# Start-up order of the first two input-projection chunks: x transposes on PE, activation splits on Scalar and Vector, half-chunk weight splits

A Trainium2 kernel in raw Bass, reviewed for correctness before it was run.

## The reference

~~~python
import jax, jax.numpy as jnp
from jax import lax
import numpy as np
D_MODEL = 2048
BATCH = 1
SEQ = 256
DEPTH = 1
CHUNK = 64
D_PLE = 256
FOX_HEAD_DIM = 64
FOX_WIDTH = D_MODEL // 2
FOX_HEADS = FOX_WIDTH // FOX_HEAD_DIM
Q_BLOCK = 128
SSD_HEAD_DIM = 64
SSD_WIDTH = D_MODEL // 2
SSD_HEADS = SSD_WIDTH // SSD_HEAD_DIM
SSD_GROUPS = 2
SSD_STATE = 128
SSD_CONV = 4
SSD_CONV_DIM = SSD_WIDTH + 2 * SSD_GROUPS * SSD_STATE
MIX_WIDTH = FOX_WIDTH + SSD_WIDTH
IN_SPLITS = [
    FOX_WIDTH,
    FOX_WIDTH,
    FOX_WIDTH,
    FOX_HEADS,
    SSD_WIDTH,
    SSD_GROUPS * SSD_STATE,
    SSD_GROUPS * SSD_STATE,
    SSD_WIDTH,
    SSD_HEADS,
]
IN_COLS = int(sum(IN_SPLITS))
D_FF = 5632
FFN_CONV = 3
EPS = 1e-6
kernel_name = "hybrid_fox_ssd_convffn_ple"
def rmsnorm(u, w):
    uf = u.astype(jnp.float32)
    y = uf * lax.rsqrt(jnp.mean(uf * uf, axis=-1, keepdims=True) + EPS)
    return (y * w.astype(jnp.float32)).astype(u.dtype)
def causal_dwconv(u, w, b):
    K = w.shape[0]
    S = u.shape[1]
    up = jnp.pad(u, ((0, 0), (K - 1, 0), (0, 0)))
    return sum(up[:, k:k + S] * w[k] for k in range(K)) + b
def fox_attention(q, k, v, f_logit, b_f):
    Bsz, S, _ = q.shape
    H, Dh = FOX_HEADS, FOX_HEAD_DIM
    scale = Dh ** -0.5
    qh = q.reshape(Bsz, S, H, Dh).transpose(0, 2, 1, 3).astype(jnp.float32)
    kh = k.reshape(Bsz, S, H, Dh).transpose(0, 2, 1, 3).astype(jnp.float32)
    vh = v.reshape(Bsz, S, H, Dh).transpose(0, 2, 1, 3).astype(jnp.float32)
    log_f = jax.nn.log_sigmoid(f_logit.astype(jnp.float32) + b_f.astype(jnp.float32))
    c = jnp.cumsum(log_f, axis=1).transpose(0, 2, 1)
    n_blk = S // Q_BLOCK
    q_blk = qh.reshape(Bsz, H, n_blk, Q_BLOCK, Dh).transpose(2, 0, 1, 3, 4)
    c_blk = c.reshape(Bsz, H, n_blk, Q_BLOCK).transpose(2, 0, 1, 3)
    k_pos = jnp.arange(S)
    def one_block(args):
        qb, cb, i = args
        s = jnp.einsum('bhqd,bhkd->bhqk', qb, kh) * scale
        s = s + cb[..., :, None] - c[..., None, :]
        q_pos = i * Q_BLOCK + jnp.arange(Q_BLOCK)
        mask = k_pos[None, :] <= q_pos[:, None]
        s = jnp.where(mask[None, None], s, -jnp.inf)
        pr = jax.nn.softmax(s, axis=-1)
        return jnp.einsum('bhqk,bhkd->bhqd', pr, vh)
    out = lax.map(one_block, (q_blk, c_blk, jnp.arange(n_blk)))
    out = out.transpose(1, 0, 3, 2, 4).reshape(Bsz, S, H * Dh)
    return out.astype(q.dtype)
def ssd_mixer(xs, Bm, Cm, z, dt_raw, conv_w, conv_b, dt_bias, A_log, D_skip, norm_w):
    Bsz, S, _ = xs.shape
    H, P, G, N, L = SSD_HEADS, SSD_HEAD_DIM, SSD_GROUPS, SSD_STATE, CHUNK
    nc = S // L
    xbc = jnp.concatenate([xs, Bm, Cm], axis=-1)
    xbc = jax.nn.silu(causal_dwconv(xbc, conv_w, conv_b))
    xs, Bm, Cm = jnp.split(xbc, [SSD_WIDTH, SSD_WIDTH + G * N], axis=-1)
    xc = xs.astype(jnp.float32).reshape(Bsz, nc, L, H, P)
    Bc = Bm.astype(jnp.float32).reshape(Bsz, nc, L, G, N)
    Cc = Cm.astype(jnp.float32).reshape(Bsz, nc, L, G, N)
    dt = jax.nn.softplus(dt_raw.astype(jnp.float32) + dt_bias.astype(jnp.float32))
    A = -jnp.exp(A_log.astype(jnp.float32))
    dtc = dt.reshape(Bsz, nc, L, H)
    a_cum = jnp.cumsum(dtc * A, axis=2)
    rep = H // G
    Bh = jnp.repeat(Bc, rep, axis=3)
    Ch = jnp.repeat(Cc, rep, axis=3)
    causal = jnp.tril(jnp.ones((L, L), dtype=bool))
    seg = a_cum[:, :, :, None, :] - a_cum[:, :, None, :, :]
    decay = jnp.exp(jnp.where(causal[None, None, :, :, None], seg, -jnp.inf))
    CB = jnp.einsum('bclgn,bcsgn->bcgls', Cc, Bc)
    CB = jnp.repeat(CB, rep, axis=2)
    y_diag = jnp.einsum('bchls,bclsh,bcsh,bcshp->bclhp', CB, decay, dtc, xc)
    decay_to_end = jnp.exp(a_cum[:, :, -1:, :] - a_cum)
    states = jnp.einsum('bcshn,bcsh,bcsh,bcshp->bchpn', Bh, decay_to_end, dtc, xc)
    chunk_decay = jnp.exp(a_cum[:, :, -1, :])
    def step(h, inp):
        st, dec = inp
        return h * dec[..., None, None] + st, h
    h0 = jnp.zeros((Bsz, H, P, N), jnp.float32)
    _, h_prev = lax.scan(step, h0, (states.transpose(1, 0, 2, 3, 4), chunk_decay.transpose(1, 0, 2)))
    h_prev = h_prev.transpose(1, 0, 2, 3, 4)
    y_off = jnp.einsum('bclhn,bchpn,bclh->bclhp', Ch, h_prev, jnp.exp(a_cum))
    y = y_diag + y_off + D_skip.astype(jnp.float32)[:, None] * xc
    y = y.reshape(Bsz, S, H * P)
    y = y * jax.nn.silu(z.astype(jnp.float32))
    return rmsnorm(y, norm_w).astype(xs.dtype)
def setup_inputs(seed: int = 0) -> dict:
    key = jax.random.key(seed)
    ks = jax.random.split(key, 24)
    f32 = jnp.float32
    def nrm(k, shape, scale):
        return jax.random.normal(k, shape, f32) * scale
    def gain(k, shape):
        return 1.0 + 0.05 * jax.random.normal(k, shape, f32)
    dt0 = jnp.exp(jax.random.uniform(ks[8], (DEPTH, SSD_HEADS), f32,
                                     np.log(1e-3).astype(np.float32), np.log(1e-1).astype(np.float32)))
    dt_bias = dt0 + jnp.log(-jnp.expm1(-dt0))
    return {
        "x": jax.random.normal(ks[0], (BATCH, SEQ, D_MODEL), f32),
        "p": jax.random.normal(ks[1], (DEPTH, BATCH, SEQ, D_PLE), f32),
        "mix_norm_w": gain(ks[2], (DEPTH, D_MODEL)),
        "w_in": nrm(ks[3], (DEPTH, D_MODEL, IN_COLS), D_MODEL ** -0.5),
        "fox_forget_bias": jax.random.uniform(ks[4], (DEPTH, FOX_HEADS), f32, 1.0, 4.0),
        "ssd_conv_w": nrm(ks[5], (DEPTH, SSD_CONV, SSD_CONV_DIM), SSD_CONV ** -0.5),
        "ssd_conv_b": nrm(ks[6], (DEPTH, SSD_CONV_DIM), 0.02),
        "ssd_dt_bias": dt_bias,
        "ssd_A_log": jnp.log(jax.random.uniform(ks[7], (DEPTH, SSD_HEADS), f32, 1.0, 16.0)),
        "ssd_D": gain(ks[9], (DEPTH, SSD_HEADS)),
        "ssd_norm_w": gain(ks[10], (DEPTH, SSD_WIDTH)),
        "w_out": nrm(ks[11], (DEPTH, MIX_WIDTH, D_MODEL), MIX_WIDTH ** -0.5),
        "ffn_norm_w": gain(ks[12], (DEPTH, D_MODEL)),
        "w_gate_up": nrm(ks[13], (DEPTH, D_MODEL, 2 * D_FF), D_MODEL ** -0.5),
        "ffn_conv_w": nrm(ks[14], (DEPTH, FFN_CONV, D_FF), FFN_CONV ** -0.5),
        "ffn_conv_b": nrm(ks[15], (DEPTH, D_FF), 0.02),
        "w_down": nrm(ks[16], (DEPTH, D_FF, D_MODEL), D_FF ** -0.5),
        "ple_norm_w": gain(ks[17], (DEPTH, D_MODEL)),
        "w_ple_gate": nrm(ks[18], (DEPTH, D_MODEL, D_MODEL), D_MODEL ** -0.5),
        "w_ple_proj": nrm(ks[19], (DEPTH, D_PLE, D_MODEL), D_PLE ** -0.5),
        "final_norm_w": gain(ks[20], (D_MODEL,)),
    }
def reference(x, p, mix_norm_w, w_in, fox_forget_bias, ssd_conv_w, ssd_conv_b, ssd_dt_bias,
              ssd_A_log, ssd_D, ssd_norm_w, w_out, ffn_norm_w, w_gate_up, ffn_conv_w,
              ffn_conv_b, w_down, ple_norm_w, w_ple_gate, w_ple_proj, final_norm_w):
    split_idx = [int(v) for v in np.cumsum(IN_SPLITS)[:-1]]
    for i in range(DEPTH):
        h = rmsnorm(x, mix_norm_w[i])
        u = h @ w_in[i]
        q, k, v, f_logit, xs, Bm, Cm, z, dt_raw = jnp.split(u, split_idx, axis=-1)
        y_fox = fox_attention(q, k, v, f_logit, fox_forget_bias[i])
        y_ssd = ssd_mixer(xs, Bm, Cm, z, dt_raw, ssd_conv_w[i], ssd_conv_b[i], ssd_dt_bias[i],
                          ssd_A_log[i], ssd_D[i], ssd_norm_w[i])
        x = x + jnp.concatenate([y_fox, y_ssd], axis=-1) @ w_out[i]
        h = rmsnorm(x, ffn_norm_w[i])
        g, up = jnp.split(h @ w_gate_up[i], [D_FF], axis=-1)
        g = causal_dwconv(g, ffn_conv_w[i], ffn_conv_b[i])
        x = x + (jax.nn.silu(g) * up) @ w_down[i]
        h = rmsnorm(x, ple_norm_w[i])
        gate = jax.nn.sigmoid(h @ w_ple_gate[i])
        x = x + gate * (p[i] @ w_ple_proj[i])
    return rmsnorm(x, final_norm_w)
_drawn_inputs = setup_inputs
def setup_inputs(seed=0):
    import zlib
    import numpy as np
    out = dict(_drawn_inputs(seed))
    spreads = {}
    factors = {'ssd_conv_b': 3.428, 'ffn_conv_b': 6.964, 'ple_norm_w': 8.0}
    for name, (base, spread) in spreads.items():
        noise = np.random.default_rng([zlib.crc32(name.encode()), seed]).standard_normal(out[name].shape)
        drawn = base * np.exp(spread * noise) if base else spread * noise
        out[name] = __import__('jax').numpy.asarray(drawn.astype(out[name].dtype))
    for name, factor in factors.items():
        out[name] = (out[name] * factor).astype(out[name].dtype)
    return out
~~~

## The kernel before

This version failed with a data race:

~~~text
PsumBankConflict: PSUM bank conflict (core 0): Activation READ(ps) and the earlier PE WRITE(ps) both use PSUM bank 0, partitions 0-31, and nothing orders them: the earlier instruction is PE instruction #12 and engine Activation is only synchronized with PE instructions through #10. Two engines may not access one 2048-byte PSUM bank within the same 32-partition quadrant at the same time, reads included and whether or not their bytes overlap (here partitions 0-127 on PE and 0-127 on Activation): the bank is one single-ported RAM per partition and the hardware does not arbitrate. On trn2 the NEFF runs to completion and NRT reports TRAINIUM_NC_ERROR_TYPE_PSUM_COLLISION (NRT_EXEC_COMPLETED_WITH_ERR, code 1004), a colliding read can return corrupted data and a colliding Activation or DVE write is mostly dropped; measured for every pairing of a PE write, an Activation read or write and a DVE read or write in one block, clean across quadrants and across banks. Order the two with a semaphore wait, or put them on different banks. (neuron-cc's scheduler fences such pairs, in a pass concourse does not run; Tile serializes the accesses to each PSUM bank.)
Prior Instruction I-1123 :  PE Matmult out=[dt.float32@ps_set+384:[[4096, 128], [1, 128]]] in=[dt.float32@ident_set:[[128, 128], [1, 128]], dt.float32@xtok_set+2176:[[4096, 128], [1, 128]]] start_tensor_calc=True stop_tensor_calc=True is_transpose=True tile_size=(128, 128) tile_position=(0, 0)  update:S[x_turned]++1
[cut]
~~~

Parts that the change does not touch are left out, as marked.

~~~python
from contextlib import ExitStack
import concourse.bass as bass
from concourse import mybir
F32 = mybir.dt.float32
F32R = mybir.dt.float32r
BF16 = mybir.dt.bfloat16
ALU = mybir.AluOpType
ACT = mybir.ActivationFunctionType
AX_X = mybir.AxisListType.X
P = 128
EPS = 1e-6
MASKED = -1e30
RING = 4
CHUNK = 1024
COLS = 512
MT = COLS // P
HALF = COLS // 2
CONV_STEPS = 7
GATE_STEPS = 8
Z_STEPS = 3
def build(nc, x, p, mix_norm_w, w_in, fox_forget_bias, ssd_conv_w, ssd_conv_b, ssd_dt_bias, ssd_A_log,
          ssd_D, ssd_norm_w, w_out, ffn_norm_w, w_gate_up, ffn_conv_w, ffn_conv_b, w_down, ple_norm_w,
          w_ple_gate, w_ple_proj, final_norm_w, out):
    _, T, D = x.shape
    TT = T // P
    KD = D // P
    DP = p.shape[3]
    H = fox_forget_bias.shape[1]
    W = ssd_norm_w.shape[1]
    HD = W // H
    WT = W // P
    CW = ssd_conv_w.shape[2]
    GN = (CW - W) // 2
    G = GN // P
    CT = CW // P
    F = ffn_conv_w.shape[2]
    FT = F // P
    KC = ssd_conv_w.shape[1]
    KF = ffn_conv_w.shape[1]
    assert T == 256 and TT == 2 and DP == 2 * P and HD == 64 and KC == 4 and KF == 3 and G == 2
    NU = F // (2 * P)
    KU = KD // 2
# ... lines 43 to 55 left out
    SET_A, SET_B, SET_C, SET_D = (2, 3), (4, 5), (0, 1), (6, 7)
    KP = KD // 2
# ... lines 58 to 69 left out
    OUT_SETS, DOWN_SETS = (SET_B, SET_A, SET_C, SET_D), (SET_C, SET_A, SET_B, SET_D)
# ... lines 71 to 76 left out
    KDN = FT // 2
    NDN = D // COLS
    n_ple = n_down + NDN * KDN
    PROJ_AT = 6
    GATE_BANKS, PROJ_BANKS = (SET_C, SET_A), SET_B
# ... lines 82 to 88 left out
    X_PIECES = [(0, 1), (1, 2)] + [(a, a + 2) for a in range(2, KD // 2, 2)]
    X_BY_ACT = (1, 2)
# ... lines 91 to 94 left out
    with ctx:
        def sb(name, shape, dt=F32):
            return ctx.enter_context(nc.sbuf_tensor(name, shape, dt))
        def sem(name):
            return ctx.enter_context(nc.semaphore(name))
# ... lines 100 to 118 left out
        top = [0]
        def at(name, shape, dt=F32, offset=None):
            size = 4 if dt != BF16 else 2
            for n in shape[1:]:
# ... lines 123 to 128 left out
        ROWS_AHEAD = 4
# ... lines 130 to 148 left out
        w_fd = at("w_fd", [P, KD, 2 * H], offset=24 * K1)
        w_fd_parts = at("w_fd_parts", [P, KD, 4 * H], F32R, offset=26 * K1)
        ssd_rows, fox_rows = at("ssd_rows", [2 * H, 3 * P]), at("fox_rows", [2 * H, T])
        ssd_rows_dram = nc.dram_tensor("ssd_rows_dram", [H, 3 * P], F32)
        fox_rows_dram = nc.dram_tensor("fox_rows_dram", [H, T], F32)
# ... lines 154 to 166 left out
        par_rows = at("par_rows", [P, 3, P], offset=58 * K1)
        mix_rows = at("mix_rows", [KD, P], offset=60 * K1)
        scan_keep, cum = at("scan_keep", [2 * H, T], offset=64 * K1), at("cum", [2 * H, T], offset=65 * K1)
        fd_raw = at("fd_raw", [4 * H, T], offset=66 * K1)
        fdt = at("fdt", [P, 6, TT, 2 * H], offset=70 * K1)
        bias_tok, a_tok = (at(n, [P, 2 * H], offset=70 * K1 + (12 + i) * 8 * H) for i, n in enumerate(("bias_tok", "a_tok")))
        idle_in = at("idle_in", [P, COLS], BF16, offset=72 * K1)
        mixHi, mixLo = at("mixHi", [P, KD, T], F32R, 0), at("mixLo", [P, KD, T], F32R, 16 * K1)
        act_parts = at("act_parts", [P, FT, 2, T], F32R, 0)
        actHi, actLo = act_parts[:, :, 0, :], act_parts[:, :, 1, :]
# ... lines 177 to 191 left out
        ps = ctx.enter_context(nc.psum_tensor("ps", [P, 8, 512], F32))
        par_ffn, par_ple = (par[:, 0, i * KD:(i + 1) * KD] for i in range(2))
        o = 2 * KD
        par_ssdn, o = par[:, 0, o:o + WT], o + WT
        par_cb, o = par[:, 0, o:o + CT], o + CT
        par_fb = par[:, 0, o:o + FT]
        par_spans = (o + FT, KC * CT + FT, 2 * FT)
        assert max(par_spans) <= P
        par_cw = [par[:, 1, i * CT:(i + 1) * CT] for i in range(KC)]
        par_fw = [par[:, 1, KC * CT:KC * CT + FT], par[:, 2, 0:FT], par[:, 2, FT:2 * FT]]
        w_landed = [sem(f"w_landed{s}") for s in range(RING)]
        w_hi_made, w_lo_made, w_used = sem("w_hi_made"), sem("w_lo_made"), sem("w_used")
        first_landed, first_hi_made, first_lo_made = map(sem, ("first_landed", "first_hi_made", "first_lo_made"))
        gain_landed, gain_turned, gain_copied = sem("gain_landed"), sem("gain_turned"), sem("gain_copied")
        par_landed, p_landed = sem("par_landed"), sem("p_landed")
        tables_loaded, idle_in_made = sem("tables_loaded"), sem("idle_in_made")
        x_landed = [sem(f"x_landed{j}") for j in range(len(X_PIECES))]
        fd_landed, small_landed, alog_landed = sem("fd_landed"), sem("small_landed"), sem("alog_landed")
        pool_step, consts_made, masks_made = sem("pool_step"), sem("consts_made"), sem("masks_made")
        par_turned, par_copied, p_turned, p_hi_made, p_lo_made = map(
            sem, ("par_turned", "par_copied", "p_turned", "p_hi_made", "p_lo_made"))
        first_turned, x_turned, x_new = sem("first_turned"), sem("x_turned"), sem("x_new")
        h_hi_made, h_lo_made = sem("h_hi_made"), sem("h_lo_made")
        x_squared, x_summed, root_made, rms_col_made, rms_spread, rms_made = map(
            sem, ("x_squared", "x_summed", "root_made", "rms_col_made", "rms_spread", "rms_made"))
        rms_placed = sem("rms_placed")
        dve_evac = sem("dve_evac")
        part_made, part_added, qk_scaled, qk_landed, conv_first = map(
            sem, ("part_made", "part_added", "qk_scaled", "qk_landed", "conv_first"))
        conv_step, silu_made = sem("conv_step"), sem("silu_made")
        xs_turned, xdt_made, xdt_hi_made, xdt_lo_made = map(sem, ("xs_turned", "xdt_made", "xdt_hi_made", "xdt_lo_made"))
        cb_ready, cb_copied = sem("cb_ready"), sem("cb_copied")
        wfd_hi_made, wfd_lo_made, fd_ready, fd_step, fd_abs, fd_exp, a_exp = map(
            sem, ("wfd_hi_made", "wfd_lo_made", "fd_ready", "fd_step", "fd_abs", "fd_exp", "a_exp"))
        fd_copied, fd_turned, falls_made, falls_turned, cum_made, cum_turned = map(
            sem, ("fd_copied", "fd_turned", "falls_made", "falls_turned", "cum_made", "cum_turned"))
        fox_rows_made, dt_copied = sem("fox_rows_made"), sem("dt_copied")
        d_paired = sem("d_paired")
        ssd_rows_made, ssd_rows_out, falls_bounded = sem("ssd_rows_made"), sem("ssd_rows_out"), sem("falls_bounded")
        q_filled, fox_rows_out, fox_rows_landed = sem("q_filled"), sem("fox_rows_out"), sem("fox_rows_landed")
        spread_landed = [sem(f"spread_landed{s}") for s in range(ROWS_AHEAD)]
        v_hi_made, v_lo_made = sem("v_hi_made"), sem("v_lo_made")
        s_ready, max_made, prob_made, inv_made, prob_normed, prob_turned, prob_hi_made, prob_lo_made = map(
# ... lines 235 to 249 left out
        def load_chunk(sp, n, src, q=0):
            if n >= RING:
                sp.wait_ge(w_lo_made, n + RING * q - RING + 1)
            sp.dma_start(w_raw[:, n % RING, :].rearrange("p (a c) -> p a c", a=src.shape[1]), src).then_inc(w_landed[n % RING], 16)
        HALVED = 2
        w_halves = (slice(0, COLS), slice(COLS, CHUNK))
        def load_halves(sp, n):
            col = front[n][0].col
            for kk, signal in enumerate((first_landed, w_landed[n])):
                sp.dma_start(w_raw[:, n, w_halves[kk]], win_v[:, 2 * n + kk, col:col + COLS]).then_inc(signal, 16)
        def load_unit_chunk(sp, n, src, q=0):
            if n >= RING:
                sp.wait_ge(w_lo_made, n + RING * q - RING + 1)
            for a in range(2):
                sp.dma_start(w_raw[:, n % RING, a * COLS:(a + 1) * COLS].rearrange("p (b c) -> p b c", b=2),
                             src[:, a, :, :]).then_inc(w_landed[n % RING], 16)
        def landed(n, q):
            in_ffn = n_ffn <= n < n_down
            halves = min(max(n - n_ffn + RING, 0), n_down - n_ffn) // RING
            return w_landed[n % RING], 16 * (n // RING + 1 + halves + q * (2 if in_ffn else 1))
        def parts(n):
            if n_last <= n < n_last + KP - 1:
                return last_hi[:, n - n_last, :], last_lo[:, n - n_last, :]
            return w_hi[:, n % RING, :], w_lo[:, n % RING, :]
        def make_hi(act, n, q=0):
            act.wait_ge(*landed(n, q))
            if RING <= n < n_last:
                act.wait_ge(w_used, n + RING * q - RING + 1)
            elif n >= n_last + KP - 1:
                act.wait_ge(w_used, n_last)
            act.activation(parts(n)[0], w_raw[:, n % RING, :], ACT.Copy).then_inc(w_hi_made, 1)
        def make_lo(dve, n, q=0):
            dve.wait_ge(w_hi_made, n + RING * q + 1)
            hi, lo = parts(n)
            dve.tensor_tensor(lo, w_raw[:, n % RING, :], hi, ALU.subtract).then_inc(w_lo_made, 1)
        def chunk_of(g, c):
            k = CHUNK // g.cols
            return g.view[:, k * c:k * c + k, g.col:g.col + g.cols]
        def multiply_by_pass(pe, n, tiles, bank_of, hi_made, lo_made, turn=None):
            def one_pass(parts_, part):
                for i, k, m, start, stop in tiles:
# ... lines 291 to 296 left out
            pe.wait_ge(*hi_made)
            pe.wait_ge(h_hi_made, top_k + 1)
            one_pass(w_hi, 0)
            pe.wait_ge(h_lo_made, top_k + 1)
# ... lines 301 to 305 left out
        def multiply_wide(pe, n, both_of, bank_of, first, last, q=0):
            pe.wait_ge(w_lo_made, n + RING * q + 1)
            tiles = CHUNK // P
            for i in range(tiles):
# ... lines 310 to 314 left out
                mm = pe.matmul(ps[:, bank_of[m], :], hi, both.rearrange("p b t -> p (b t)"),
                               start=False, stop=last and k == tiles // len(bank_of) - 1, skip_group_check=True)
            return mm.then_inc(w_used, 1)
        def pair_tiles(first, last):
            return [(kk, m, first and kk == 0, last and kk == 1) for kk in range(2) for m in range(MT)]
        WIDE_BANKS = ((0, 1, 2, 3), (4, 5, 6, 7))
# ... lines 321 to 327 left out
        def multiply_group(pe, n, g, c, only=(0, 1)):
# ... lines 329 to 345 left out
            if n < n_last or (last and only == (1,)):
                mm.then_inc(w_used, 1)
        evacuated = {"q0": (dve_evac, 1)} | {n: (part_added, i + 1) for i, n in enumerate(wide_names)}
        evacuated |= {f"v{i}": (v_lo_made, TT * (i + 1)) for i in range(2)}
        NORM = KD // 2
# ... lines 351 to 371 left out
        LEAD = 3
        TURN_AFTER = 2
# ... lines 374 to 444 left out
        SQUARE_X_AT = (4, 6)
        SPREAD1_AT = 4
        U_IN, U_TAPS, U_SILU, U_ACT, U_HI, U_LO = LEAD, LEAD + 1, LEAD + 2, LEAD + 3, LEAD + 4, LEAD + 4
        assert U_LO < KU
        GROUP = KP + 1
        SIG_AT, MUL_AT, ADD_AT, SQUARE_AT, GAIN_AT = (GROUP - 1 + LEAD + j for j in (0, 1, 4, 5, 6))
# ... lines 451 to 457 left out
        S_BANKS = (0, 1, 7)
        TURN_BANK, SPARE_BANK = 6, 7
        X_BANKS = (0, 1, 6, 7)
        XS_BANKS = (0, 1, 6, 7)
# ... lines 462 to 530 left out
        def _(pool):
# ... lines 532 to 583 left out
            FERRIED_BEFORE = {ROWS_AHEAD: ("k0a", "k0b"), 7: ("q1a",), 10: ("q1b",), 13: ("k1a",), H: ("k1b",)}
# ... lines 585 to 615 left out
        @block.tensor
        def _(pe):
            def keep_busy(times):
                for _ in range(times):
                    pe.matmul(ps[:, 5, :], idle_in[:, 0:P], idle_in[:, :], start=True, stop=True)
            pe.wait_ge(idle_in_made, 1)
            keep_busy(6)
            pe.wait_ge(consts_made, 4)
            pe.wait_ge(gain_landed, 16)
            pe.transpose(ps[:, 4, 0:KD], mix_rows[:, :], ident[0:KD, 0:KD]).then_inc(gain_turned, 1)
            def turn_x(b):
                for j, (first, _) in enumerate(X_PIECES):
                    if b == first:
                        pe.wait_ge(x_landed[j], 16)
                if b >= len(X_BANKS):
                    pe.wait_ge(h_lo_made, 2 * (b - len(X_BANKS)) + 2)
                for kk in range(2):
                    for t in range(TT):
                        k = 2 * b + kk
                        mm = pe.transpose(ps[:, X_BANKS[b % len(X_BANKS)], kk * T + t * P:kk * T + t * P + P],
                                          xtok[:, t, k * P:(k + 1) * P], ident[:, :])
                    if b == 0 and kk == 0:
                        mm.then_inc(first_turned, 1)
                mm.then_inc(x_turned, 1)
            keep_busy(1)
            turn_x(0)
            keep_busy(2)
            def multiply_q0(c):
                g = front[c][0]
                tiles = [(i, 2 * c + kk, m, first, last) for i, (kk, m, first, last) in
                         enumerate(pair_tiles(c == 0, c == g.chunks - 1))]
                early = (1, 2, 4, 6)[c] if c < 4 else None
                if c < HALVED:
                    multiply_by_pass(pe, c, tiles[:MT], g.banks, (first_hi_made, c + 1), (first_lo_made, c + 1))
                    multiply_by_pass(pe, c, tiles[MT:], g.banks, (w_hi_made, c + 1), (w_lo_made, c + 1),
                                     lambda: turn_x(early)).then_inc(w_used, 1)
                    if c > 0:
                        turn_x(early + 1)
                    return
                multiply_by_pass(pe, c, tiles, g.banks, (w_hi_made, c + 1), (w_lo_made, c + 1),
                                 early and (lambda: turn_x(early))).then_inc(w_used, 1)
                if early:
                    turn_x(early + 1)
            def turn_par():
                pe.wait_ge(par_landed, 16 * 12)
                pe.wait_ge(h_lo_made, KD)
                for i, r in enumerate(par_spans):
                    mm = pe.transpose(ps[:, 1, i * P:i * P + r], par_rows[0:r, i, :], ident[0:r, 0:r])
                mm.then_inc(par_turned, 1)
            def turn_p():
                pe.wait_ge(p_landed, 16)
                pe.wait_ge(h_lo_made, KD)
                for kk in range(2):
                    for t in range(TT):
                        mm = pe.transpose(ps[:, 0, kk * T + t * P:kk * T + t * P + P],
                                          ptok[:, t, kk * P:(kk + 1) * P], ident[:, :])
                mm.then_inc(p_turned, 1)
            def spread_rms(norm, bank):
                pe.wait_ge(rms_col_made, norm + 1)
# ... lines 675 to 685 left out
            def turn_columns(i, banks, new):
                pe.wait_ge(x_new, new)
                for m in range(MT):
                    for t in range(TT):
                        k = MT * i + m
                        mm = pe.transpose(ps[:, banks[m // 2], m % 2 * T + t * P:m % 2 * T + (t + 1) * P],
                                          xtok[:, t, k * P:(k + 1) * P], ident[:, :])
                mm.then_inc(x_turned, 1)
            def turn_out(i):
                turn_columns(i, OUT_SETS[i], TT * (i + 1))
            def turn_down(g):
                turn_columns(g, DOWN_SETS[g], TT * (NDN + g + 1))
            def fd():
                pe.wait_ge(wfd_lo_made, 1)
                for k in range(KD):
                    pe.matmul(ps[0:4 * H, TURN_BANK, 0:T], w_fd_parts[:, k, :], hHi[:, k, :],
                              start=k == 0, stop=False, skip_group_check=True)
                    mm = pe.matmul(ps[0:2 * H, TURN_BANK, 0:T], w_fd_parts[:, k, 0:2 * H], hLo[:, k, :],
                                   start=False, stop=k == KD - 1, skip_group_check=True)
                mm.then_inc(fd_ready, 1)
            def turn_fd():
# ... lines 707 to 732 left out
            STATE_ORDER = ((probT_hi, 2 * HD, 1), (probT_lo, HD, 1), (probT_lo, HD, 0), (probT_hi, 2 * HD, 0))
            VALUE_ORDER = ((probT_hi, 2 * HD, 0), (probT_hi, 2 * HD, 1), (probT_lo, HD, 1), (probT_lo, HD, 0))
# ... lines 735 to 824 left out
            for j in range(2):
                for k in range(KU):
                    if j == 0:
                        if k == 0:
                            for name in ("o1", "o2"):
                                pe.wait_ge(*evacuated[name])
                        pe.wait_ge(h_lo_made, KD + 2 * k + 2)
                    elif k == 0:
                        pe.wait_ge(rms_made, 2)
                        pe.wait_ge(*evacuated["o3"])
                    ffn_chunk(n_ffn + j * KU + k, k, j)
                    if j == 0 and k == TURN_AFTER - 1:
                        turn_out(NDN - 1)
                    if j == 0 and k == SPREAD1_AT:
                        pe.wait_ge(*evacuated["o0"])
                        spread_placed(1, OUT_SETS[0][0])
# ... lines 841 to 846 left out
            for g in range(NDN):
                n0 = n_down + g * KDN
                def chunk(j):
# ... lines 850 to 853 left out
                    for kk, t in order:
                        a, b = (o_[:, 2 * j + kk, t * P:(t + 1) * P] for o_ in (actHi, actLo))
                        hi, lo = (w[:, n % RING, kk * COLS:(kk + 1) * COLS] for w in (w_hi, w_lo))
                        dst = ps[:, DOWN_SETS[g][t], :]
                        pe.matmul(dst, a, hi, start=first and kk == 0, stop=False)
                        pe.matmul(dst, a, lo, start=False, stop=False)
                        mm = pe.matmul(dst, b, hi, start=False, stop=last and kk == 1)
                    return mm.then_inc(w_used, 1)
                if g < 3:
                    pe.wait_ge(ffn_out, NU + g // 2)
                pe.wait_ge(ffn_lo, NU - 2 if g == 0 else NU)
                for j in range(KDN):
                    if g == 0 and j == KDN - RING:
                        pe.wait_ge(ffn_lo, NU)
                    chunk(j)
                    if g > 0 and j == TURN_AFTER - 1:
                        turn_down(g - 1)
            for n, (g, c) in enumerate(tail):
                i = n // GROUP
                if g.name[:2] == "pg" and c == 0:
                    if i < 2:
                        pe.wait_ge(*evacuated[f"dn{i}"])
                    else:
                        pe.wait_ge(ple_sig, TT * (i - 1))
                if g.name[:2] == "pp":
                    if i == 0:
                        pe.wait_ge(*evacuated["dn2"])
                    else:
                        pe.wait_ge(ple_mul, TT * i)
                if g.name == "pg0":
                    pe.wait_ge(h_lo_made, 2 * KD + 2 * c + 2)
                multiply_group(pe, n_ple + n, g, c, (0, 1) if i < NDN - 1 or g.name[:2] == "pp" else (0,))
                if n == TURN_AFTER - 1:
                    turn_down(NDN - 1)
            for n, (g, c) in enumerate(tail):
                if n >= len(tail) - GROUP and g.name[:2] == "pg":
                    multiply_group(pe, n_ple + n, g, c, (1,))
        @block.scalar
        def _(act):
            def copy(dst, src, scale=1.0):
                return act.activation(dst, src, ACT.Copy, scale=scale)
            def make_h(norm, k, gain):
                source, turn = turned_x(norm, k)
                act.wait_ge(*((first_turned, 1) if norm == 0 and k == 0 else (x_turned, turn)))
                copy(hHi[:, k, :], source, gain[:, k:k + 1]).then_inc(h_hi_made, 1)
            def square_columns(norm, i):
                for t in range(TT):
                    done_ = TT + NDN * TT * (norm - 1) + TT * i + t
                    act.wait_ge(x_new, NDN * TT * (norm - 1) + TT * i + t + 1)
                    act.wait_ge(x_squared, done_)
                    act.activation(sq[:, :, :], xtok[:, t, i * COLS:(i + 1) * COLS], ACT.Square,
                                   accum_out=x_ssq[:, norm - 1, t, i:i + 1]).then_inc(x_squared, 1)
            def root_x(norm):
                if norm == 0:
                    act.wait_ge(x_squared, TT)
                    act.wait_ge(tables_loaded, 1)
                else:
                    act.wait_ge(x_summed, norm)
                act.activation(root[:, T:T + TT], x_sum[:, norm, :], ACT.Sqrt, bias=eps[:, :], scale=1.0 / D).then_inc(root_made, 1)
            def conv_silu(u):
                act.wait_ge(conv_step, CONV_STEPS * (u + 1))
                dst = bcT[:, 2 * u:2 * u + 2, :] if u < 2 else xsT[:, 2 * (u - 2):2 * (u - 2) + 2, :]
                act.activation(dst, conv_out[:, u % 2, :, :], ACT.Silu).then_inc(silu_made, 1)
            def leave_v(g):
                act.wait_ge(w_used, done[g.name] + 1)
                half = int(g.name[1])
                heads = slice(half * H // 2, (half + 1) * H // 2)
# ... lines 921 to 927 left out
            def take_part(g):
                i = wide_names.index(g.name)
                act.wait_ge(w_used, done[g.name] + 1)
                if i >= 2:
                    act.wait_ge(*part_freed[wide_names[i - 2]])
                copy(part_of(g)[:, :, :], ps[:, g.banks[0]:g.banks[0] + 2, T:2 * T]).then_inc(part_made, 1)
            def conv_first_tap(u):
                act.wait_ge(conv_step, CONV_STEPS * u + 1)
# ... lines 936 to 941 left out
            def turn_xs(half):
                heads = slice(half * H // 2, (half + 1) * H // 2)
                for t in range(TT):
                    act.wait_ge(xdt_made, TT * half + t + 1)
                    copy(xdt_parts[:, t, heads, 0:HD],
                         xdt[:, t, half * COLS:(half + 1) * COLS].rearrange("p (h d) -> p h d", d=HD)).then_inc(xdt_hi_made, 1)
            def p_hi():
                act.wait_ge(p_turned, 1)
                copy(pHi[:, :, :], ps[:, 0, :]).then_inc(p_hi_made, 1)
            def stats0():
                p_hi()
# ... lines 953 to 965 left out
            def fox(i):
                if 2 <= i < H + 2:
                    h = i - 2
                    act.wait_ge(prob_turned, h + 1)
                    if h >= 2:
                        act.wait_ge(o_ready, h - 1)
                    copy(probT_hi[:, h % 2, :], ps[:, TURN_BANK, 0:3 * P]).then_inc(prob_hi_made, 1)
                if i >= 3:
                    h = i - 3
                    act.wait_ge(o_ready, h + 1)
                    if h >= 2:
                        act.wait_ge(y_made, h - 1)
                    copy(y_part[:, h % 2, :], ps[HD:2 * HD, s_bank(h + 1), 0:T]).then_inc(y_part_made, 1)
                if i < H:
                    h = i
# ... lines 981 to 986 left out
            def ssd(i):
                if 1 <= i < H + 1:
                    h = i - 1
                    act.wait_ge(m_made, h + 1)
                    if h >= 2:
                        act.wait_ge(yo_ready, h - 1)
                    copy(mT_hi[:, h % 2, :], mT[:, h % 2, :]).then_inc(m_hi_made, 1)
                if i >= 2:
                    h = i - 2
                    act.wait_ge(yo_ready, h + 1)
                    if h >= 2:
                        act.wait_ge(y_summed, h - 1)
                    copy(y_part[:, h % 2, :], ps[HD:2 * HD, s_bank(h), 0:T]).then_inc(yo_part_made, 1)
                if i < H:
                    h = i
# ... lines 1002 to 1012 left out
            def split_fox(b):
                act.wait_ge(y_made, H)
                copy(mixHi[:, 2 * b:2 * b + 2, :], y_foxT[:, 2 * b:2 * b + 2, :]).then_inc(mix_hi_made, 1)
            def gate_norm():
                act.wait_ge(y_sums_made, 1)
                act.activation(root[:, 0:T], ps[:, SPARE_BANK, 0:T], ACT.Sqrt, bias=eps[:, :], scale=1.0 / W).then_inc(y_root_made, 1)
            def split_ssd(b):
                act.wait_ge(y_normed, 2 * b + 2)
                copy(mixHi[:, WT + 2 * b:WT + 2 * b + 2, :], xsT[:, 2 * b:2 * b + 2, :]).then_inc(mix_hi_made, 1)
            def leave_out(i):
                square_columns(1, i)
            def turn_out(i):
                for k in range(MT * i, MT * (i + 1)):
                    make_h(1, k, par_ffn)
            def leave_down(g):
                square_columns(2, g)
            def turn_down(g):
                for k in range(MT * g, MT * (g + 1)):
                    make_h(2, k, par_ple)
            steps = dict(take_part=take_part, conv_first=conv_first_tap, leave_v=leave_v, leave_z=leave_z, stats0=stats0, fd=fd, fox=fox, ssd=ssd, turn_xs=turn_xs,
                         conv_silu=conv_silu, split_fox=split_fox, gate_norm=gate_norm, split_ssd=split_ssd, leave_out=leave_out, turn_out=turn_out)
            act.dma_start(mix_rows[:, :], mix_norm_w[0].rearrange("(r p) -> r p", p=P)).then_inc(gain_landed, 16)
            x_v = x[0].rearrange("(t p) n -> p t n", p=P)
            for j in X_BY_ACT:
                cols = slice(2 * X_PIECES[j][0] * P, 2 * X_PIECES[j][1] * P)
                act.dma_start(xtok[:, :, cols], x_v[:, :, cols]).then_inc(x_landed[j], 16)
            act.wait_ge(consts_made, 4)
            copy(root[:, 0:1], eps[:, :]).then_inc(tables_loaded, 1)
            act.wait_ge(gain_copied, 1)
            for n in range(len(front)):
                if n < HALVED:
                    for kk, (arrived, made) in enumerate(((first_landed, first_hi_made), (w_landed[n], w_hi_made))):
                        make_h(0, 2 * n + kk, par_mix)
                        act.wait_ge(arrived, 16 * (n + 1) if kk == 0 else 16)
                        copy(w_hi[:, n, w_halves[kk]], w_raw[:, n, w_halves[kk]]).then_inc(made, 1)
                else:
                    if n != HALVED and n < NORM:
                        make_h(0, 2 * n, par_mix)
                        make_h(0, 2 * n + 1, par_mix)
                    make_hi(act, n)
                    if n == HALVED:
                        make_h(0, 2 * n, par_mix)
                        make_h(0, 2 * n + 1, par_mix)
                if n in SQUARE_X_AT:
                    square_x(SQUARE_X_AT.index(n))
                if n == NORM - 1:
                    root_x(0)
                    act.wait_ge(fd_landed, 32)
                    copy(w_fd_parts[:, :, 0:2 * H], w_fd[:, :, :]).then_inc(wfd_hi_made, 1)
                run(act_after, n, steps)
            def ffn_unit_part(u, half, unit_end):
                act.wait_ge(w_used, unit_end)
                act.wait_ge(ffn_out, u + 1)
                for part, a in ((sumsq, 0), (sq, 2)):
                    b = WIDE_BANKS[half][a]
                    copy(part[:, :, :], ps[:, b:b + 2, T:2 * T]).then_inc(ffn_part, 1)
            def ffn_unit_silu(u):
                act.wait_ge(ffn_step, u * GATE_STEPS + GATE_STEPS)
                act.activation(silu_g[:, :, :], gate_out[:, :, :], ACT.Silu).then_inc(ffn_silu, 1)
            def ffn_unit_hi(u):
                act.wait_ge(ffn_act, u + 1)
                dst = actHi[:, 2 * u:2 * u + 2, :] if isinstance(u, int) else actHi[:, bass.ds(u * 2, 2), :]
                copy(dst, gate_out[:, :, :]).then_inc(ffn_hi, 1)
            def ffn_steps(k, u, half, unit_end):
                if k == U_IN:
# ... lines 1078 to 1114 left out
            def ple_sigmoid(i, only=(0, 1)):
                for t in only:
# ... lines 1117 to 1119 left out
                    else:
                        act.wait_ge(w_used, n_ple + GROUP * (i + 1) if i < NDN - 1 else n_last + 1)
                    if i > 0:
                        act.wait_ge(ple_mul, TT * (i - 1) + t + 1)
# ... lines 1124 to 1141 left out
                        ple_sigmoid(i)
                    if n == i * GROUP + SQUARE_AT:
                        for t in range(TT):
                            square(i, t)
            for t in range(TT):
                ple_sigmoid(NDN - 1, (t,))
                act.activation(out_root[:, t:t + 1], eps[:, :], ACT.Sqrt).then_inc(tables_loaded, 1)
                square(NDN - 1, t)
                act.wait_ge(out_sum_made, t + 1)
                act.wait_ge(tables_loaded, 2 + 2 * t)
                act.activation(out_root[:, t:t + 1], out_sum[:, t:t + 1], ACT.Sqrt, bias=eps[:, :], scale=1.0 / D).then_inc(out_root_made, 1)
                act.wait_ge(out_gained, TT * (NDN - 1))
                act.wait_ge(out_rms_made, t + 1)
                for i in range(NDN // 2):
                    piece = xtok[:, t, i * COLS:(i + 1) * COLS]
                    copy(piece, piece, out_rms[:, t:t + 1]).then_inc(out_final_act, 1)
                if t == 0:
                    act.activation(unread[:, :], eps[:, :], ACT.Sigmoid).then_inc(tables_loaded, 1)
        @block.vector
        def _(dve):
            def make_h(norm, k, gain):
                dve.wait_ge(h_hi_made, k + 1 if norm == 0 and k < 2 * HALVED else norm * KD + k // 2 * 2 + 2)
                dve.scalar_tensor_tensor(hLo[:, k, :], turned_x(norm, k)[0], gain[:, k:k + 1], hHi[:, k, :],
                                         ALU.mult, ALU.subtract).then_inc(h_lo_made, 1)
            def add_columns(i, banks):
                for t in range(TT):
                    cols = xtok[:, t, i * COLS:(i + 1) * COLS]
                    dve.tensor_tensor(cols, ps[:, banks[t], :], cols, ALU.add).then_inc(x_new, 1)
            def sum_columns(norm):
                dve.wait_ge(x_squared, TT + NDN * TT * norm)
                dve.reduce_sum(x_sum[:, norm, :], x_ssq[:, norm - 1, :, :], AX_X).then_inc(x_summed, 1)
            def invert_root(norm):
                dve.wait_ge(root_made, norm + 1)
                dve.reciprocal(rms_col[:, :], root[:, T:T + TT]).then_inc(rms_col_made, 1)
            def place_rms(norm):
                dve.wait_ge(rms_col_made, norm + 1)
                for t in range(TT):
                    dve.tensor_scalar(sumsq[:, 0, t * P:(t + 1) * P], ident[:, :], rms_col[:, t:t + 1], None,
                                      ALU.mult).then_inc(rms_placed, 1)
            def copy_rms(norm, bank):
                dve.wait_ge(rms_spread, norm + 1)
                for j in range(2):
                    ins = dve.tensor_copy(rms[:, j, :], ps[:, bank, 0:T])
                ins.then_inc(rms_made, 1)
                dve.wait_ge(rms_made, norm + 1)
            pair = lambda bank: ps[:, bank, :].rearrange("p (a t) -> p a t", a=2)
            def conv_taps(u, a, b):
                dve.wait_ge(conv_first, 2 * u + 2)
# ... lines 1190 to 1197 left out
            def leave_q0():
                dve.wait_ge(w_used, done["q0"] + 1)
                for b in range(2):
                    for e, q in enumerate((qE, qO)):
# ... lines 1202 to 1273 left out
            def make_row(attention):
                c = cum[:, :]
                if not attention:
# ... lines 1277 to 1282 left out
                    dve.tensor_copy(ssd_rows[:, 0:P], c[:, 0:P]).then_inc(ssd_rows_made, 1)
                    dve.tensor_scalar(ssd_rows[:, P:T], c[:, P:T], c[:, P - 1:P], None, ALU.add).then_inc(ssd_rows_made, 1)
                    dve.tensor_copy(ssd_rows[:, T:3 * P], c[:, P:T]).then_inc(ssd_rows_made, 1)
                    return
                dve.tensor_scalar(fox_rows[:, :], c, -1.0, None, ALU.mult).then_inc(fox_rows_made, 1)
            def cums():
                dve.wait_ge(cum_turned, 1)
# ... lines 1290 to 1394 left out
            def leave_out(i):
                dve.wait_ge(w_used, done[f"o{i}"] + 1)
                add_columns(i, OUT_SETS[i])
            def turn_out(i):
                for k in range(MT * i, MT * (i + 1)):
                    make_h(1, k, par_ffn)
            def leave_down(g):
                dve.wait_ge(w_used, n_down + (g + 1) * KDN)
                add_columns(g, DOWN_SETS[g])
            def turn_down(g):
# ... lines 1405 to 1418 left out
            dve.wait_ge(gain_turned, 1)
            dve.tensor_copy(par_mix[:, :], ps[:, 4, 0:KD]).then_inc(gain_copied, 1)
            dve.wait_ge(gain_copied, 1)
            for n in range(len(front)):
                if n < HALVED:
                    for kk, (hi_made, lo_made) in enumerate(((first_hi_made, first_lo_made), (w_hi_made, w_lo_made))):
                        make_h(0, 2 * n + kk, par_mix)
                        dve.wait_ge(hi_made, n + 1)
                        half = w_halves[kk]
                        dve.tensor_tensor(w_lo[:, n, half], w_raw[:, n, half], w_hi[:, n, half], ALU.subtract).then_inc(lo_made, 1)
                else:
                    if n < NORM:
# ... lines 1431 to 1478 left out
            def ffn_steps(k, u, half, unit_end):
                if k == U_IN:
                    dve.wait_ge(w_used, unit_end)
                    ffn_unit_conv(u, half, half)
                if k == U_TAPS:
# ... lines 1484 to 1571 left out
_INS = ["x", "p", "mix_norm_w", "w_in", "fox_forget_bias", "ssd_conv_w", "ssd_conv_b", "ssd_dt_bias", "ssd_A_log",
        "ssd_D", "ssd_norm_w", "w_out", "ffn_norm_w", "w_gate_up", "ffn_conv_w", "ffn_conv_b", "w_down",
        "ple_norm_w", "w_ple_gate", "w_ple_proj", "final_norm_w"]
def kernel(**inputs):
# ... lines 1576 to 1580 left out
    for name in _INS:
        a = np.ascontiguousarray(inputs[name])
        arrays[f"in_{name}"] = a
        args.append(nc.dram_tensor(f"in_{name}", a.shape, mybir.dt.from_np(a.dtype), kind="ExternalInput").ap())
    out = nc.dram_tensor("out_x", arrays["in_x"].shape, F32, kind="ExternalOutput").ap()
# ... lines 1586 to 1589 left out
~~~

## The change

The change removes the early signal sent after the first transposed tile. Scalar now reads a transposed bank only once the whole bank is written, and Vector reads it only once Scalar has finished both tiles of the pair. To keep the start short, Scalar splits the first half chunk of weights while x is still being transposed. PE turns the second pair of x tiles between the two half passes of chunk 0. The halved weight loads for the first two chunks stay as they were.

~~~diff
--- before.py
+++ after.py
@@ -209,9 +209,9 @@
         fd_landed, small_landed, alog_landed = sem("fd_landed"), sem("small_landed"), sem("alog_landed")
         pool_step, consts_made, masks_made = sem("pool_step"), sem("consts_made"), sem("masks_made")
         par_turned, par_copied, p_turned, p_hi_made, p_lo_made = map(
             sem, ("par_turned", "par_copied", "p_turned", "p_hi_made", "p_lo_made"))
-        first_turned, x_turned, x_new = sem("first_turned"), sem("x_turned"), sem("x_new")
+        x_turned, x_new = sem("x_turned"), sem("x_new")
         h_hi_made, h_lo_made = sem("h_hi_made"), sem("h_lo_made")
         x_squared, x_summed, root_made, rms_col_made, rms_spread, rms_made = map(
             sem, ("x_squared", "x_summed", "root_made", "rms_col_made", "rms_spread", "rms_made"))
         rms_placed = sem("rms_placed")
@@ -633,25 +633,25 @@
                     for t in range(TT):
                         k = 2 * b + kk
                         mm = pe.transpose(ps[:, X_BANKS[b % len(X_BANKS)], kk * T + t * P:kk * T + t * P + P],
                                           xtok[:, t, k * P:(k + 1) * P], ident[:, :])
-                    if b == 0 and kk == 0:
-                        mm.then_inc(first_turned, 1)
                 mm.then_inc(x_turned, 1)
             keep_busy(1)
             turn_x(0)
             keep_busy(2)
             def multiply_q0(c):
                 g = front[c][0]
                 tiles = [(i, 2 * c + kk, m, first, last) for i, (kk, m, first, last) in
                          enumerate(pair_tiles(c == 0, c == g.chunks - 1))]
-                early = (1, 2, 4, 6)[c] if c < 4 else None
+                early = (None, None, 4, 6)[c] if c < 4 else None
                 if c < HALVED:
                     multiply_by_pass(pe, c, tiles[:MT], g.banks, (first_hi_made, c + 1), (first_lo_made, c + 1))
+                    if c == 0:
+                        turn_x(1)
                     multiply_by_pass(pe, c, tiles[MT:], g.banks, (w_hi_made, c + 1), (w_lo_made, c + 1),
-                                     lambda: turn_x(early)).then_inc(w_used, 1)
-                    if c > 0:
-                        turn_x(early + 1)
+                                     (lambda: turn_x(2)) if c == 1 else None).then_inc(w_used, 1)
+                    if c == 1:
+                        turn_x(3)
                     return
                 multiply_by_pass(pe, c, tiles, g.banks, (w_hi_made, c + 1), (w_lo_made, c + 1),
                                  early and (lambda: turn_x(early))).then_inc(w_used, 1)
                 if early:
@@ -893,9 +893,9 @@
             def copy(dst, src, scale=1.0):
                 return act.activation(dst, src, ACT.Copy, scale=scale)
             def make_h(norm, k, gain):
                 source, turn = turned_x(norm, k)
-                act.wait_ge(*((first_turned, 1) if norm == 0 and k == 0 else (x_turned, turn)))
+                act.wait_ge(x_turned, turn)
                 copy(hHi[:, k, :], source, gain[:, k:k + 1]).then_inc(h_hi_made, 1)
             def square_columns(norm, i):
                 for t in range(TT):
                     done_ = TT + NDN * TT * (norm - 1) + TT * i + t
@@ -1040,12 +1040,18 @@
             copy(root[:, 0:1], eps[:, :]).then_inc(tables_loaded, 1)
             act.wait_ge(gain_copied, 1)
             for n in range(len(front)):
                 if n < HALVED:
-                    for kk, (arrived, made) in enumerate(((first_landed, first_hi_made), (w_landed[n], w_hi_made))):
-                        make_h(0, 2 * n + kk, par_mix)
-                        act.wait_ge(arrived, 16 * (n + 1) if kk == 0 else 16)
-                        copy(w_hi[:, n, w_halves[kk]], w_raw[:, n, w_halves[kk]]).then_inc(made, 1)
+                    if n > 0:
+                        make_h(0, 2 * n, par_mix)
+                        make_h(0, 2 * n + 1, par_mix)
+                    act.wait_ge(first_landed, 16 * (n + 1))
+                    copy(w_hi[:, n, w_halves[0]], w_raw[:, n, w_halves[0]]).then_inc(first_hi_made, 1)
+                    if n == 0:
+                        make_h(0, 0, par_mix)
+                        make_h(0, 1, par_mix)
+                    act.wait_ge(w_landed[n], 16)
+                    copy(w_hi[:, n, w_halves[1]], w_raw[:, n, w_halves[1]]).then_inc(w_hi_made, 1)
                 else:
                     if n != HALVED and n < NORM:
                         make_h(0, 2 * n, par_mix)
                         make_h(0, 2 * n + 1, par_mix)
@@ -1159,9 +1165,9 @@
                     act.activation(unread[:, :], eps[:, :], ACT.Sigmoid).then_inc(tables_loaded, 1)
         @block.vector
         def _(dve):
             def make_h(norm, k, gain):
-                dve.wait_ge(h_hi_made, k + 1 if norm == 0 and k < 2 * HALVED else norm * KD + k // 2 * 2 + 2)
+                dve.wait_ge(h_hi_made, norm * KD + k // 2 * 2 + 2)
                 dve.scalar_tensor_tensor(hLo[:, k, :], turned_x(norm, k)[0], gain[:, k:k + 1], hHi[:, k, :],
                                          ALU.mult, ALU.subtract).then_inc(h_lo_made, 1)
             def add_columns(i, banks):
                 for t in range(TT):
~~~

## The check

The check is the build for the chip, then a run in the instruction-level simulator with its race detector on. The run must end, and the outputs must be finite and agree with the reference within bounds. The ways it can end:

A. it passes
B. a data race: two accesses to the same memory (SBUF, PSUM or DRAM) that nothing orders, a PSUM bank conflict among them
C. a semaphore race: a wait that different increments can meet, or an increment or clear that is not ordered with a wait and can change what the wait sees
D. deadlock or hang: instructions wait on each other for ever, whether the build finds the cycle, the simulator stops, or the run times out
E. NaN or inf turns up in an output or on the way
F. wrong values: finite, but they differ from the reference by more than the check allows
G. a read of memory that was never written or still holds another tile's data, or an access out of bounds
H. the build refuses the kernel: no space, an operand or instruction that the hardware rules do not allow, or a check of the builder such as low-precision accumulation
I. the chip stops the program with an error

## The review, before the run

**The reported conflict.** `turn_x(0)` writes four transposes into bank 0 and only the last carries `x_turned`. Scalar's `make_h` now does `act.wait_ge(x_turned, turn)`, with turn 1 for k = 0 and 1. PE does not write bank 0 again until `turn_x(4)`, which waits for `h_lo_made >= 2`. Closed.

**Scalar against Vector on one bank.** Vector now waits for `norm * KD + k // 2 * 2 + 2`. For k = 0 and 1 that is 2, so both Scalar reads of bank 0 are over. For k = 2 and 3 it is 4. The old `k + 1` would have let both engines read bank 0 together. Closed.

**Coverage of the turns.**
- Chunk 0 issues turn 1, chunk 1 issues 2 and 3, chunk 2 issues 4 and 5, chunk 3 issues 6 and 7. With `turn_x(0)` that makes eight, in order.
- Banks run 0, 1, 6, 7, 0, 1, 6, 7.
- The reuse waits on `h_lo_made` are 2, 4, 6, 8.
- `early` is None for chunks 0 and 1, but that branch returns without using it.

**Deadlock over chunks 0 and 1.**
- Scalar makes w_hi half 0, then h0 and h1, then half 1.
- Vector needs `h_hi_made` 2, then `first_hi_made` 1, then `w_hi_made` 1. All come from Scalar with no wait on PE beyond `x_turned` 1.
- PE's first pass needs h_hi, h_lo, first_hi and first_lo at 1, then issues `turn_x(1)`.
- Scalar at n = 1 needs `x_turned` 2, which that turn supplies.
- PE's chunk 1 passes need `h_lo_made` 3 and 4. Turns 2 and 3 then feed n = 2 and n = 3.
- No cycle.

**Other items found safe.**
- Bank 4: Vector's gain copy precedes `gain_copied`, Scalar waits for it before its loop, and PE's products wait on Scalar.
- Bank 5: `keep_busy` has no reader.
- Ring reuse: `w_used` and `w_lo_made` still rise once per chunk for chunks 0 and 1. `w_landed[n]` gets 16 per halved chunk, which agrees with `landed`.
- Shapes, dtypes and arithmetic are unchanged; only the order moves.

**Least trusted place: `first_landed`.** `load_halves` sends the first half of chunk 0 and the first half of chunk 1 to the same semaphore: `enumerate((first_landed, w_landed[n]))`, each adding 16. The two DMAs fill different slots, and `load_halves` contains no wait, so both are probably in flight from the start.

Scalar then does `act.wait_ge(first_landed, 16 * (n + 1))`. The first wait asks for 16 while up to 32 may be on the way. A DMA's 16 is the sum of separate engine completions. The Trainium skill's page "DMA: Bandwidth & Descriptors" says two in-flight DMAs sharing a semaphore can satisfy the earlier threshold before the earlier transfer has fully landed. It also says that one issuing queue does not make completions FIFO. Chunk 1's half, or a mixture of both, could release the read of `w_raw[:, 0, w_halves[0]]`.

Elsewhere the kernel avoids this. `x_landed` is one semaphore per piece, `w_landed` and `spread_landed` are one per slot, and `fd_landed` and `par_landed` are awaited only at their totals.

The previous version had the same sharing. Its Scalar stream, however, called `make_h(0, 0)` before the first `first_landed` wait, so the bank conflict would have stopped the run first. The old error therefore does not clear this wait. In the new order it is Scalar's first wait in the loop. A wait on the sync engine between the two `load_halves` calls could make it safe, and that call site is not shown. One semaphore per halved chunk would remove the doubt.

Chances: A 0.41, B 0.09, C 0.42, D 0.03, E 0.01, F 0.02, G 0.01, H 0.01, I 0.00.

Forecast: C

## The result

The version failed with a semaphore race.

~~~text
SemaphoreRace: Activation (I-5878) waits for semaphore $107 first_landed >= 16, which can be met by SP (I-117) (incremented it to 16) and also by SP (I-119) (incremented it to 32): on hardware the wait may pass after either.
~~~

## The repair

A later version passed the same check. Against the failing version:

~~~diff
--- before.py
+++ after.py
@@ -195,19 +195,20 @@
         par_ssdn, o = par[:, 0, o:o + WT], o + WT
         par_cb, o = par[:, 0, o:o + CT], o + CT
         par_fb = par[:, 0, o:o + FT]
         par_spans = (o + FT, KC * CT + FT, 2 * FT)
         assert max(par_spans) <= P
         par_cw = [par[:, 1, i * CT:(i + 1) * CT] for i in range(KC)]
         par_fw = [par[:, 1, KC * CT:KC * CT + FT], par[:, 2, 0:FT], par[:, 2, FT:2 * FT]]
         w_landed = [sem(f"w_landed{s}") for s in range(RING)]
         w_hi_made, w_lo_made, w_used = sem("w_hi_made"), sem("w_lo_made"), sem("w_used")
-        first_landed, first_hi_made, first_lo_made = map(sem, ("first_landed", "first_hi_made", "first_lo_made"))
+        first_landed = [sem(f"first_landed{n}") for n in range(2)]
+        first_hi_made, first_lo_made = sem("first_hi_made"), sem("first_lo_made")
         gain_landed, gain_turned, gain_copied = sem("gain_landed"), sem("gain_turned"), sem("gain_copied")
         par_landed, p_landed = sem("par_landed"), sem("p_landed")
         tables_loaded, idle_in_made = sem("tables_loaded"), sem("idle_in_made")
         x_landed = [sem(f"x_landed{j}") for j in range(len(X_PIECES))]
         fd_landed, small_landed, alog_landed = sem("fd_landed"), sem("small_landed"), sem("alog_landed")
         pool_step, consts_made, masks_made = sem("pool_step"), sem("consts_made"), sem("masks_made")
         par_turned, par_copied, p_turned, p_hi_made, p_lo_made = map(
             sem, ("par_turned", "par_copied", "p_turned", "p_hi_made", "p_lo_made"))
         x_turned, x_new = sem("x_turned"), sem("x_new")
@@ -249,19 +250,19 @@
         block = ctx.enter_context(nc.Block())
         def load_chunk(sp, n, src, q=0):
             if n >= RING:
                 sp.wait_ge(w_lo_made, n + RING * q - RING + 1)
             sp.dma_start(w_raw[:, n % RING, :].rearrange("p (a c) -> p a c", a=src.shape[1]), src).then_inc(w_landed[n % RING], 16)
         HALVED = 2
         w_halves = (slice(0, COLS), slice(COLS, CHUNK))
         def load_halves(sp, n):
             col = front[n][0].col
-            for kk, signal in enumerate((first_landed, w_landed[n])):
+            for kk, signal in enumerate((first_landed[n], w_landed[n])):
                 sp.dma_start(w_raw[:, n, w_halves[kk]], win_v[:, 2 * n + kk, col:col + COLS]).then_inc(signal, 16)
         def load_unit_chunk(sp, n, src, q=0):
             if n >= RING:
                 sp.wait_ge(w_lo_made, n + RING * q - RING + 1)
             for a in range(2):
                 sp.dma_start(w_raw[:, n % RING, a * COLS:(a + 1) * COLS].rearrange("p (b c) -> p b c", b=2),
                              src[:, a, :, :]).then_inc(w_landed[n % RING], 16)
         def landed(n, q):
             in_ffn = n_ffn <= n < n_down
@@ -1038,19 +1039,19 @@
                 act.dma_start(xtok[:, :, cols], x_v[:, :, cols]).then_inc(x_landed[j], 16)
             act.wait_ge(consts_made, 4)
             copy(root[:, 0:1], eps[:, :]).then_inc(tables_loaded, 1)
             act.wait_ge(gain_copied, 1)
             for n in range(len(front)):
                 if n < HALVED:
                     if n > 0:
                         make_h(0, 2 * n, par_mix)
                         make_h(0, 2 * n + 1, par_mix)
-                    act.wait_ge(first_landed, 16 * (n + 1))
+                    act.wait_ge(first_landed[n], 16)
                     copy(w_hi[:, n, w_halves[0]], w_raw[:, n, w_halves[0]]).then_inc(first_hi_made, 1)
                     if n == 0:
                         make_h(0, 0, par_mix)
                         make_h(0, 1, par_mix)
                     act.wait_ge(w_landed[n], 16)
                     copy(w_hi[:, n, w_halves[1]], w_raw[:, n, w_halves[1]]).then_inc(w_hi_made, 1)
                 else:
                     if n != HALVED and n < NORM:
                         make_h(0, 2 * n, par_mix)
~~~

## Why

The fault is one semaphore shared by two DMAs, with a wait on the partial count.

`load_halves` runs `for kk, signal in enumerate((first_landed, w_landed[n])):` and ends each DMA with `.then_inc(signal, 16)`. For chunk 0 the first half adds 16 to `first_landed`, and for chunk 1 the first half adds another 16 to the same semaphore. The function holds no wait, so nothing in it keeps the second DMA back until the first has been consumed.

Scalar then executes `act.wait_ge(first_landed, 16 * (n + 1))`. At n = 0 this asks for 16. Two increments of 16 are on the way, and either can be the one that brings the count to 16. The tool says this of its two SP instructions: I-117 "incremented it to 16" and I-119 "incremented it to 32", and "on hardware the wait may pass after either".

The two instruction numbers fit the order in `load_halves`: chunk 0 first half, chunk 0 second half, chunk 1 first half. That mapping is an inference, because the call site is left out.

At n = 1 the wait asks for 32. Both DMAs are needed for that, so this wait is not the one reported. The second halves are safe as well: `w_landed[n]` is one semaphore per ring slot, `load_halves` raises it once per chunk, and the slot's next load through `load_chunk` first waits for a `w_lo_made` count that comes after `act.wait_ge(w_landed[n], 16)` is met.

The diff did not create the sharing. The version before had the same `load_halves` and asked for `16 * (n + 1) if kk == 0`. Its run ended on the bank conflict in `ps` bank 0. The diff removed that conflict, and the next run reported the semaphore.

**The repair.** `first_landed` becomes `[sem(f"first_landed{n}") for n in range(2)]`, one per halved chunk. `load_halves` signals `first_landed[n]`, and Scalar does `act.wait_ge(first_landed[n], 16)`. Each semaphore now has a single DMA, whose full count is 16, so only that DMA can satisfy the wait. This is a cure and not a silencing: the wait again means that this half of `w_raw` has landed.

The three lines work together. The separate line for `first_hi_made, first_lo_made` only takes those two out of the old `map` call. They stay shared by both chunks, which is sound, because each is raised by one engine in its own order and each increment is a single step.

The repair changes nothing else and the check then passed. So the new order of `make_h`, the weight copies and the turns had no further fault that this check finds.

A wait on SP that holds chunk 1's first half until chunk 0's has landed should also order the two. That is not run, and it would delay a start-up load.

The evidence does not settle whether stale weights would have been read in any actual execution. The tool reports that the order is open, not that bytes were wrong.

## On a chip

It can do harm: the Trainium skill's page "DMA: Bandwidth & Descriptors" says a DMA's 16 is the sum of up to 16 independent engine completions, and that two in-flight DMAs sharing a semaphore were seen on trn2 to release a wait while some partitions were still stale. Here Scalar could then copy unfinished bytes of `w_raw[:, 0, w_halves[0]]` into `w_hi` and spoil the q0 products with no error raised. No chip run is shown, so how often the timing would allow it is open.

## The review in hindsight

The review was right and named the exact wait. The deciding step was reading `enumerate((first_landed, w_landed[n]))` together with `act.wait_ge(first_landed, 16 * (n + 1))` and counting "16 while up to 32 may be on the way". It also saw that the old bank conflict had hidden the sharing, so the earlier error message did not vouch for this wait.

The odds were close, 0.42 for C against 0.41 for A. The remaining doubt was a possible wait on the sync engine between the two `load_halves` calls, and that call site is left out above, so the caution has a reason. The printed lines still leaned further toward C than that: `load_halves` has no wait of its own, and for the first `RING` chunks `load_chunk` too skips its wait (`if n >= RING:`).

## What to carry to other kernels

For every DMA semaphore, list all DMAs that raise it and compare their sum with each wait. For a wait below the sum, check whether a later DMA can be issued before the earlier ones have landed; if it can, give each in-flight buffer its own semaphore, as the Trainium skill's page "DMA: Bandwidth & Descriptors" advises. When a change removes the first reported error, check again the waits it moves or leaves alone: a run that stopped early does not clear them.
